# A change to a kernel

A Trainium2 kernel in Tile. Each change is traced through the code before it is run; then its result is given, and at the end why.

## The inputs

From the reference program:

~~~python
D_MODEL = 1024
BATCH = 1
SEQ = 1024
DEPTH = 2
DEC_BATCH = 8
DEC_SEQ = 4
PAST_LEN = 1024
PAGE_SIZE = 128
N_SSM = (DEPTH + 1) // 2
N_ATT = DEPTH // 2
NORM_EPS = 1e-5
D_FF = 4 * D_MODEL
NEG_INF = -1e30
S5_WIDTH = D_MODEL // 2
S5_GROUP = 16
S5_GROUPS = S5_WIDTH // S5_GROUP
S5_STATE = 64
SSD_INNER = D_MODEL
SSD_HEAD_DIM = 64
SSD_HEADS = SSD_INNER // SSD_HEAD_DIM
SSD_STATE = 128
SSD_GROUPS = 4
SSD_CONV = 4
SSD_CONV_DIM = SSD_INNER + 2 * SSD_GROUPS * SSD_STATE
SSD_CHUNK = 128
MIX_EVEN = S5_WIDTH + SSD_INNER
IN_EVEN = S5_WIDTH + SSD_INNER + SSD_CONV_DIM + SSD_HEADS
N_HEADS = 16
HEAD_DIM = D_MODEL // N_HEADS
N_KV = 2
HEADS_PER_KV = N_HEADS // N_KV
KV_W = N_KV * HEAD_DIM
ROPE_DIM = HEAD_DIM // 4
ROPE_THETA = 500000.0
ATT_SCALE = HEAD_DIM ** -0.5
CMP_LEN = 32
CMP_STRIDE = 16
CMP_HIDDEN = 2 * HEAD_DIM
SEL_LEN = 64
SEL_TOPK = 16
FORCE_BONUS = 1e4
WINDOW = 512
ATT_QBLOCK = 128
SEL_QBLOCK = 64
IN_ODD = N_HEADS * HEAD_DIM + 6 * KV_W + 3 * N_HEADS
~~~

## The kernel

This version passes the check below. Parts that the changes do not touch are left out, as marked.

~~~python
from contextlib import ExitStack
import numpy as np
import concourse.bass as bass
import concourse.tile as tile
from concourse import mybir
F32 = mybir.dt.float32
F32R = mybir.dt.float32r
BF = mybir.dt.bfloat16
I32 = mybir.dt.int32
AF = mybir.ActivationFunctionType
OP = mybir.AluOpType
AX = mybir.AxisListType
PSUM = bass.MemoryType.PSUM
D = 1024
TP = 1024
NB, NS = 8, 4
TS = NB * NS
NT = TP + TS
CH = 352
KD = D // 128
SLOT = NT
EPS = 1e-5
# ... lines 23 to 32 left out
    tri_s = np.zeros((128, 32)); tri_s[:32] = same & (s[:, None] <= s[None, :])
# ... lines 34 to 158 left out
def build(nc, tc, ins, outs, dbg=None):
# ... lines 160 to 162 left out
def merge(main, side):
    n, m, j = len(main), len(side), 0
    for i, f in enumerate(main):
        f()
        while j < m and (j + 1) * n <= (i + 1) * m:
            side[j]()
            j += 1
    while j < m:
        side[j]()
        j += 1
def _build(ctx, nc, tc, ins, outs, dbg):
# ... lines 174 to 176 left out
    def new_phase(name):
# ... lines 178 to 181 left out
        phase.append((e, e.enter_context(tc.tile_pool(name=name, bufs=1, reuse_waits="tile")),
                      e.enter_context(tc.tile_pool(name=name + "_ps", bufs=1, space=PSUM, reuse_waits="tile")), name))
    dp = ctx.enter_context(tc.tile_pool(name="dram", bufs=1, space=bass.MemoryType.DRAM))
    NSLOT = 25
    V, S, T = nc.vector, nc.scalar, nc.tensor
    cnt = [0]
    def slot(dt=F32, name="s"):
        cnt[0] += 1
        return sp.tile([128, SLOT], dt, name=f"{name}{cnt[0]}", tag="s", bufs=NSLOT)
# ... lines 191 to 193 left out
    def ptile(dt, name, tag, bufs, n=SLOT):
        cnt[0] += 1
        return phase[-1][1].tile([128, n], dt, name=f"{name}{cnt[0]}", tag=tag, bufs=bufs)
    XBUFS = {"l0": (8, 1088), "mlp": (10, SLOT), "att": (10, 1088)}
    def xslot(dt=F32, name="x"):
        return ptile(dt, name, "x", *XBUFS[phase[-1][3]])
# ... lines 200 to 202 left out
    def px(name="px"):
        cnt[0] += 1
        return phase[-1][2].tile([128, 512], F32, name=f"{name}{cnt[0]}", tag="px", bufs=3 if phase[-1][3] == "att" else 4)
    def mm():
        if phase[-1][3] != "att":
            cnt[0] += 1
            return phase[-1][2].tile([128, 512], F32, name=f"mm{cnt[0]}", tag="mm", bufs=4)
        if mmh:
            return mmh.pop()
        p = sc_t()
        mmh.append(p[:, 512:1024])
        return p[:, 0:512]
    def half(dt=F32, name="h"):
        cnt[0] += 1
        return sp.tile([128, 512], dt, name=f"{name}{cnt[0]}", tag="h", bufs=8)
    def const(name, shape, dt=F32, own=False):
        return (phase[-1][1] if own else cp).tile(shape, dt, name=name)
    _, coff = _consts()
    csb = const("csts", [128, ins["csts"].shape[1]])
    nc.scalar.dma_start(csb, ins["csts"])
    C = {k: csb[:, o:o + n] for k, (q, o, n) in coff.items() if q == "csts"}
    def more_consts(q):
        t = slot(F32, q)
        nc.scalar.dma_start(t[:, :ins[q].shape[1]], ins[q])
        C.update({k: t[:, o:o + n] for k, (p, o, n) in coff.items() if p == q})
    ident = C["ident"]
    def param(n, own=False):
        ap = ins[n]
        t = const("p_" + n, [128, ap.shape[1]], own=own)
        nc.scalar.dma_start(t, ap)
# ... lines 233 to 240 stand in the diff
    units += [(ins["w_ob"][j], 1024) for j in range(8)]
    U_MLP = [len(units), 0]
    def mlp_units(l):
        up = lambda j: (ins[f"w_up{l}"][j], 1024)
# ... lines 245 to 251 left out
    units += mlp_units(0)
    U_IO = len(units)
    units += [(ins["w_io256"][j], 1024) for j in range(8)] + [(ins["w_io272"][j], 1088) for j in range(6)]
    U_OO = len(units)
    units += [(ins["w_oo"][j], 1024) for j in range(8)]
# ... lines 257 to 274 stand in the diff
        hi, lo = hi or slot(F32R, name), slot(F32R, name)
        S.activation(hi[:, :NT], src[:, :NT], AF.Copy, scale=g)
        V.scalar_tensor_tensor(lo[:, :NT], src[:, :NT], g, hi[:, :NT].bitcast(F32), op0=OP.mult, op1=OP.subtract)
        return hi, lo
    def split1(src, name, al=slot):
        hi, lo = al(F32R, name), al(F32R, name)
# ... lines 281 to 283 left out
    def sq_acc(acc, src, first):
        if first:
            S.activation(acc[:, :NT], src, AF.Square)
        else:
            t = xslot(F32, "sq")
            S.activation(t[:, :NT], src, AF.Square)
            V.tensor_tensor(acc[:, :NT], acc[:, :NT], t[:, :NT], OP.add)
    def ms_tok(acc, name):
        p = px()
        for i in range(9):
            n = min(128, NT - i * 128)
            T.matmul(p[:n, i:i + 1], acc[:, i * 128:i * 128 + n], C["ones"][:, 0:1], start=True, stop=True)
        r = const(name, [128, 9])
        V.memset(r, 1.0)
        V.tensor_scalar(r[:, :8], p[:, :8], 1.0 / D, EPS, op0=OP.mult, op1=OP.add)
        V.tensor_scalar(r[:TS, 8:9], p[:TS, 8:9], 1.0 / D, EPS, op0=OP.mult, op1=OP.add)
        return r
    def bcast_tok(r, name, out=None):
        out = out or slot(F32, name)
        for q in range(3):
            p = px()
            for j in range(3):
                i = q * 3 + j
                T.transpose(p[:, j * 128:(j + 1) * 128], r[:, i:i + 1].to_broadcast([128, 128]), ident)
            n = min(384, NT - q * 384)
            S.copy(out[:, q * 384:q * 384 + n], p[:, :n])
        return out
    def rstd_of(r):
        S.activation(r, r, AF.Sqrt)
        V.reciprocal(r, r)
    def dense(ui, act, ks, evac, M=128, off=0, first=True, last=True):
        def chunk(c):
            def f():
# ... lines 317 to 319 left out
                hi, lo = hl[ui]
                p = mm()
                n = len(ks)
                for j, k in enumerate(ks):
                    xh, xl = act[k]
                    xh, xl = xh[:, c * CH:(c + 1) * CH], xl[:, c * CH:(c + 1) * CH]
                    wh, wl = (t[:, off + j * M:off + (j + 1) * M] for t in (hi, lo))
# ... lines 327 to 331 left out
                if c == 0 and first:
                    w_split(ui + 1)
                if c == 2 and first:
                    w_load(ui + 2)
                if c == 2 and last:
                    hl[ui] = None
# ... lines 338 to 360 stand in the diff
    glub = param("s5_glub", True)
    glut = param("s5_glu", True)
    s5k, s5t = slot(F32, "s5k"), slot(F32, "s5t")
    s5hp = s5k[:, 736:768]
    sgn = C["sgn"]
    are, aim = s5a[:, :GRP], s5a[:, GRP:]
# ... lines 367 to 373 left out
    def cmul(o_r, o_i, ar, ai, br, bi, t1, t2):
        V.tensor_tensor(t1, ar, br, OP.mult)
        V.tensor_tensor(t2, ai, bi, OP.mult)
        V.tensor_tensor(o_r, t1, t2, OP.subtract)
        V.tensor_tensor(t1, ar, bi, OP.mult)
        V.tensor_tensor(t2, ai, br, OP.mult)
        V.tensor_tensor(o_i, t1, t2, OP.add)
    Yt = slot(F32, "s5y")
# ... lines 382 to 387 stand in the diff
        V.tensor_tensor(q(2), aim, dtb, OP.mult)
        BIG = 12582912.0
# ... lines 390 to 396 stand in the diff
        V.scalar_tensor_tensor(q(4), q(3), -c3, q(4), op0=OP.mult, op1=OP.add)
        V.tensor_scalar(q(4), q(4), 3.141592, -3.141592, op0=OP.min, op1=OP.max)
        S.activation(q(5), q(4), AF.Sin)
        V.tensor_scalar(q(6), q(4), -1.0, None, op0=OP.mult)
        V.tensor_tensor(q(6), q(6), q(4), OP.max)
        V.tensor_scalar(q(6), q(6), -1.0, float(np.pi / 2), op0=OP.mult, op1=OP.add)
# ... lines 403 to 417 left out
        V.tensor_scalar(q(14), pw(0, 1), 1.0, None, op0=OP.subtract)
# ... lines 419 to 430 left out
    def s5_bbar():
# ... lines 432 to 442 left out
        V.tensor_tensor(Y2, Y2, t, OP.subtract)
    s5x = slot(F32, "s5x")
# ... lines 445 to 454 stand in the diff
    z_d = dp.tile([8, 128, NT], F32, name="z_d")
# ... lines 456 to 465 stand in the diff
        def evac(c, p):
            if c == 0:
                U[j] = slot(F32, "u")
# ... lines 469 to 481 stand in the diff
        def evac(c, p):
# ... lines 483 to 492 stand in the diff
        g0 = 8 * j
        v3 = lambda t, a, n: t[:, :a * n].rearrange("p (a n) -> p a n", n=n)
        def prep1():
            ca = ptile(F32, "CA", "big", 2, 1152)
# ... lines 497 to 504 left out
        def prep2():
# ... lines 506 to 508 left out
            r = half(F32, "R")
            S.copy(r[:, :128], p[:, :128])
            p2 = px()
            T.transpose(p2[:, :128], r[:, :128], ident)
            S.copy(r[:, 128:240], p2[:, :112])
            V.scalar_tensor_tensor(r[:, 240:256], C["eye16"], d5[:, j:j + 1], p2[:, 112:128], op0=OP.mult, op1=OP.add)
# ... lines 515 to 521 stand in the diff
            st["T"] = tv
        def prep3():
            w, t = slot(F32, "WT"), slot(F32, "WTt")
            shp = lambda z: z[:, :1024].rearrange("p (g t c) -> p g t c", t=8, c=16)
            for q, (o, y) in enumerate(((w, Y1), (t, Y2))):
                V.tensor_tensor(shp(o), y[:, g0:g0 + 8, None, :].to_broadcast([128, 8, 8, 16]),
# ... lines 528 to 535 left out
        def tables():
# ... lines 537 to 564 left out
            S.activation(si[:, :1024], si[:, :1024], AF.Copy, scale=sgn)
            st["cos"], st["sin"] = v3(co, 8, 128), v3(si, 8, 128)
        def load_u():
# ... lines 568 to 575 stand in the diff
                nc.sync.dma_start(Ut[t * 16:(t + 1) * 16, :, 8:136], ud[t])
            for s in range(4):
                nc.sync.dma_start(Ut[s * 16:(s + 1) * 16, :, 0:8], usd[s])
                nc.sync.dma_start(Uw[64 + s * 16:80 + s * 16], usd[s])
            st["U"], st["Uw"] = Ut, Uw
# ... lines 581 to 587 stand in the diff
            for i in range(8):
                T.matmul(p[:, i * 8:(i + 1) * 8], st["W"][:, i, :], st["Uw"][:, i, :], start=True, stop=True)
            S.copy(wn[:, :64], p[:, :64])
# ... lines 591 to 614 left out
        def states():
# ... lines 616 to 619 left out
            H = xslot(F32, "H")
            h0 = st["h0"]
# ... lines 622 to 628 stand in the diff
            V.tensor_tensor(t1, h0[:, 1], pw(1, 4, slice(g0, g0 + 8))[:, :, None].to_broadcast([128, 8, 8]), OP.mult)
            V.tensor_tensor(o, h0[:, 0], pw(0, 4, slice(g0, g0 + 8))[:, :, None].to_broadcast([128, 8, 8]), OP.mult)
            V.tensor_tensor(o, o, v3(st["wn"], 8, 8), OP.add)
            V.scalar_tensor_tensor(t1, t1, sgn, o, op0=OP.mult, op1=OP.subtract)
            V.tensor_scalar(o, t1, -1.0, None, op0=OP.mult)
            nc.sync.dma_start(outs["s5_s"][:, g0 * 8:g0 * 8 + 64], st["wn"][:, 256:320])
            st["H"] = Hv
        def out(i0, n):
# ... lines 637 to 643 left out
            S.copy(st["Y"][:, i0:i0 + n, :], p[:, :n * 136].rearrange("p (g n) -> p g n", n=136))
        def store():
            yd = ya_d[j].rearrange("(g e) t n -> t e g n", e=16)
            for t in range(8):
                nc.sync.dma_start(yd[7 - t], st["Y"][t * 16:(t + 1) * 16])
# ... lines 649 to 748 stand in the diff
            V.memset(xp[:, 0:3], 0.0)
            V.tensor_copy(xs[:, :, 0:3], convs[:, n])
            V.tensor_copy(convo[:, n, 0:3], xp[:, 1024:1027])
            V.tensor_copy(convo[:, n, 3:27].rearrange("p (b k) -> p b k", k=3), xs[:, :, 4:7])
            XC[n] = a = slot(F32, "xc")
            asm = a[:, TP:NT].rearrange("p (b s) -> p b s", s=NS)
            cw = lambda k: convw[:, 4 * n + k:4 * n + k + 1]
            S.activation(a[:, :TP], xp[:, 0:TP], AF.Identity, scale=cw(0), bias=convb[:, n:n + 1])
            S.activation(asm, xs[:, :, 0:NS], AF.Identity, scale=cw(0), bias=convb[:, n:n + 1])
            for k in range(1, 4):
# ... lines 759 to 771 stand in the diff
            return XC[4 * g + 2 + o]
        h4 = slice(4 * g, 4 * g + 4)
# ... lines 774 to 779 left out
        def load(q):
            cb = xslot(F32, "csb")
# ... lines 782 to 785 left out
        def stage_a(q):
# ... lines 787 to 790 left out
            cb = st["csb", q]
            e = xslot(F32, "E")
# ... lines 793 to 801 stand in the diff
                cc = slice((2 * q + c) * 128, (2 * q + c + 1) * 128)
                T.matmul(p[:, c * 128:(c + 1) * 128], bl(0)[:, cc], bl(1)[:, cc], start=True, stop=True)
            for c in range(2):
                cc = slice((2 * q + c) * 128, (2 * q + c + 1) * 128)
                T.transpose(p[:, 256 + c * 128:256 + (c + 1) * 128], bl(0)[:, cc], ident)
            cbm, bt = half(F32, "cbm"), None
# ... lines 808 to 811 left out
            for c in range(2):
                cc = slice((2 * q + c) * 128, (2 * q + c + 1) * 128)
                for i in range(2):
                    T.transpose(p[:, c * 256 + i * 128:c * 256 + (i + 1) * 128], x(i)[:, cc], ident)
            xd = xslot(F32, "xd")
            xv = lambda o: xd[:, o:o + 512].rearrange("p (c h d) -> p c h d", c=2, h=4)
            V.tensor_tensor(xv(0), p.rearrange("p (c h d) -> p c h d", c=2, h=4),
                            DTT[:, 2 * q:2 * q + 2, h4, None].to_broadcast([128, 2, 4, 64]), OP.mult)
            V.tensor_tensor(xv(512), xv(0), DEC[:, 2 * q:2 * q + 2, h4, None].to_broadcast([128, 2, 4, 64]), OP.mult)
            st[q] = (v(e), v(cb), cbm, xd)
# ... lines 822 to 829 stand in the diff
            for c in range(2):
                T.matmul(p[:, c * 256:(c + 1) * 256], cbm[:, 256 + c * 128:256 + (c + 1) * 128],
                         xd[:, 512 + c * 256:512 + (c + 1) * 256], start=True, stop=True)
# ... lines 833 to 839 stand in the diff
                    V.tensor_tensor(s.rearrange("p (h d) -> p h d", h=4), st["S", n].rearrange("p (h d) -> p h d", h=4),
                                    DCB[:, n, h4, None].to_broadcast([128, 4, 64]), OP.mult)
                    V.tensor_tensor(s, s, p[:, c * 256:(c + 1) * 256], OP.add)
                st["S", n + 1] = s
            if q == 3:
                nc.sync.dma_start(outs["ssd_p"][:, g * 256:(g + 1) * 256], st["S", 8])
        def stage_c(q):
            e, cs, cbm, xd = st[q]
# ... lines 848 to 868 left out
        def samp_a():
            cb = half(F32, "csbs")
# ... lines 871 to 882 left out
            cbm, e = w[:TS, 0:32], w[:TS, 32:160].rearrange("p (h l) -> p h l", h=4)
            V.tensor_tensor(cbm, p[:TS, 0:32], C["tri_s"][:TS], OP.mult)
# ... lines 885 to 898 left out
        def samp_b():
# ... lines 900 to 916 left out
        def samp_c(i):
# ... lines 918 to 929 left out
        def fin(i):
            if not yacc:
                yacc[0] = slot(F32, "yacc")
                sq_acc(yacc[0], YB[2 * g + i][:, :NT], True)
            else:
                sq_acc(yacc[0], YB[2 * g + i][:, :NT], False)
            if g < 3:
# ... lines 937 to 952 stand in the diff
    def load_ya(j):
        y, o = xslot(F32, "ya"), slot(F32, "yo")
        nc.sync.dma_start(y[:, :1088].rearrange("p (t n) -> p t n", t=8), ya_d[j])
        w = half(F32, "glu")
# ... lines 957 to 975 left out
    def oa_unit(d):
        def evac(c, p):
            if c == 0:
                ACC[d] = slot(F32, "acc")
                nc.sync.dma_start(ACC[d][:, :NT], ins["xT"][d])
            a = ACC[d][:, c * CH:(c + 1) * CH]
            V.tensor_tensor(a, a, p[:, :CH], OP.add)
# ... lines 983 to 985 left out
    main = []
# ... lines 987 to 1006 left out
    def ob_unit(d):
        def evac(c, p):
            a = ACC[d][:, c * CH:(c + 1) * CH]
            t = half(F32, "ot")
            V.tensor_tensor(t[:, :CH], p[:, :CH], rBs[:, c * CH:(c + 1) * CH], OP.mult)
            V.tensor_tensor(a, a, t[:, :CH], OP.add)
            if c == 2:
                resid(d, ACC[d], g_mlp[:, d:d + 1], X1, acc1, res_d[0])
                ACC[d] = None
# ... lines 1016 to 1023 left out
    def mlp(l, X, acc, finish):
        st = {"u": U_MLP[l], "H": {}, "Y": {}}
# ... lines 1026 to 1029 left out
        def up(f):
            b = {}
            def evac(c, p):
                if c == 0:
                    st["H"][f % 4, f // 4] = xslot(F32R, "hh"), xslot(F32R, "hl")
                hi, lo = (t[:, c * CH:(c + 1) * CH] for t in st["H"][f % 4, f // 4])
                t, h = half(F32, "rl"), half(F32, "h")
                S.activation(t[:, :CH], p[:, :CH], AF.Relu)
                V.tensor_tensor(h[:, :CH], t[:, :CH], p[:, :CH], OP.mult)
                S.copy(hi, h[:, :CH])
                V.tensor_tensor(lo, h[:, :CH], hi.bitcast(F32), OP.subtract)
# ... lines 1041 to 1043 left out
        def down(G, d):
            def evac(c, p):
                cc = slice(c * CH, (c + 1) * CH)
# ... lines 1047 to 1055 left out
                res = half(F32, "res")
# ... lines 1057 to 1101 left out
    V.tensor_scalar(rq, r2, 0.125, None, op0=OP.mult)
# ... lines 1103 to 1123 left out
    def tok_block(ui, N, o, tt, evac):
        m = 128 if tt < 8 else TS
        def f():
            p = mm()
            for h in range(2):
                hi, lo = hl[ui + h]
                for j in range(4):
                    xh, xl = (t[:, tt * 128:tt * 128 + m] for t in X2[4 * h + j])
                    wh, wl = (t[:, j * N:(j + 1) * N] for t in (hi, lo))
                    T.matmul(p[:m, :N], xh, wh, start=(h == 0 and j == 0), stop=False)
                    T.matmul(p[:m, :N], xh, wl, start=False, stop=False)
                    T.matmul(p[:m, :N], xl, wh, start=False, stop=(h == 1 and j == 3))
            evac(tt, m, p)
        return f
    def kv_block(b):
        H = {}
# ... lines 1140 to 1188 left out
            def f():
                cl[tt]()
                post(tt - 1)
# ... lines 1192 to 1194 left out
        def evac(tt, m, p):
            q = half(F32, "q")[:, :256]
            q4 = q[:m].rearrange("p (h d) -> p h d", d=64)
            S.activation(q4, p[:m, :256].rearrange("p (h d) -> p h d", d=64), AF.Copy, scale=rq[:m, tt:tt + 1])
            rope(q4[:, :, 0:8], q4[:, :, 8:16], tt, [m, 4, 8], m)
            if tt < 8:
                nc.sync.dma_start(q_d[tt][:, b * 256:(b + 1) * 256], q)
            else:
                nc.sync.dma_start(qs_d.rearrange("p (h g d) -> p g h d", h=8, g=2)[:, b // 2, 4 * (b % 2):4 * (b % 2) + 4], q4)
# ... lines 1204 to 1247 left out
        st = {"XT": []}
# ... lines 1249 to 1324 left out
        st = {}
# ... lines 1326 to 1370 left out
        st = {"k": {}}
# ... lines 1372 to 1509 left out
    F = lambda f, *a: (lambda: f(*a))
# ... lines 1511 to 1547 left out
    def s_stage(g, qb, a):
        lo = 0 if a == 0 else max(0, qb - 4)
# ... lines 1550 to 1575 left out
        def norm(h):
            P = PP[g, qb, a, h]
            gc = (g * 8 + h) * 3 + 1 + a
            V.reciprocal(b["s"][:, h:h + 1], b["s"][:, h:h + 1])
            V.tensor_scalar(P, P, b["s"][:, h:h + 1], GT[:, qb, gc:gc + 1], op0=OP.mult, op1=OP.mult)
        def head(h):
            def f():
                scores(h)
                if h:
# ... lines 1585 to 1591 stand in the diff
            def f():
                t = [None] * 2
                for i in range(2):
                    t[i] = ptile(F32, "PT", "pt", 4, 512)
# ... lines 1596 to 1603 stand in the diff
                        del PP[g, qb, a, h]
            return f
        def pv(kb):
            def f():
                if a == 0 and kb == 0:
                    cnt[0] += 1; PV[g, qb] = phase[-1][2].tile([128, 512], F32, name=f"pv{cnt[0]}", tag="pv", bufs=1)
                v = VC[kb // 4][:, (kb % 4) * 256 + a * 128 + g * 64:(kb % 4) * 256 + a * 128 + g * 64 + 64]
                t = PTS.pop((g, qb, a, kb))
                for i in range(2):
                    T.matmul(PV[g, qb][i * 64:(i + 1) * 64, :], v, t[i],
                             start=(a == 0 and kb == 0), stop=False)
# ... lines 1615 to 1661 left out
    F = lambda f, *a: (lambda: f(*a))
# ... lines 1663 to 1679 left out
    for n, (g, qb, a) in enumerate(seq):
# ... lines 1681 to 1689 left out
        if a == 1:
            c1, tail = c_stage(g, qb)
            cur += c1
        body = []
        merge([F(body.append, f) for f in cur], [F(body.append, f) for f in prev])
# ... lines 1695 to 1704 left out
    OH = []
    for k in range(8):
        OH.append((xslot(F32R, "oh"), slot(F32R, "ol")))
    for c in range(3):
        for k in range(8):
            o = half(F32, "ok")[:, :CH]
            hi, lo = (t[:, c * CH:(c + 1) * CH] for t in OH[k])
# ... lines 1712 to 1716 left out
    def oo_unit(d):
        def evac(c, p):
            if c == 0:
                ACC[d] = slot(F32, "acc")
                nc.sync.dma_start(ACC[d][:, :NT], res_d[1][d])
            a = ACC[d][:, c * CH:(c + 1) * CH]
            V.tensor_tensor(a, a, p[:, :CH], OP.add)
            if c == 2:
                resid(d, ACC[d], g_mlp[:, 8 + d:9 + d], X3, acc3, res_d[2])
                ACC[d] = None
# ... lines 1727 to 1751 left out
def kernel(**inputs):
    import concourse.bacc as bacc
    from concourse.bass_utils import run_bass_kernel_spmd
    a = _prep(inputs)
    a.update(_consts()[0])
# ... lines 1757 to 1763 stand in the diff
    A = np.ascontiguousarray
    y = o["yT"].reshape(D, NT).T
    corder = []
    for g in range(4):
        corder += [2 * g, 2 * g + 1, 8 + g, 12 + g]
    cv = np.empty((16, 128, 27), np.float32)
# ... lines 1770 to 1781 left out
~~~

## The check

Each version is built for the chip and then run in the instruction-level simulator with its race detector on. The run must end, and the outputs must be finite and agree with the reference within bounds. A version can fail by a data race, a semaphore race, a deadlock, NaN or inf, wrong values, a read of memory that it has not written, or a refusal by the build. The simulator fills memory that was never written with NaN and refuses most reads of bytes that still belong to an earlier tile. Tile gives a tile its slot at its first write; tiles of one tag take their slots in the order in which the code first writes them, while other ready work may be reordered; a deadlock over slots is found when the kernel is built.

## Change 1, to the kernel above

~~~diff
--- before.py
+++ after.py
@@ -233,8 +233,10 @@
         return t
     g_even = param("norm_mix_even")
     units = [(ins["w_in_e"][j], 1024) for j in range(12)]
+    SPILL = 4
+    units += [(ins["w_in_e"][j], 1024) for j in range(12, 12 + SPILL)]
     units += [(ins["w_dt"], 128)]
-    units += [(ins["w_in_e"][j], 1024) for j in range(12, 28)]
+    units += [(ins["w_in_e"][j], 1024) for j in range(12 + SPILL, 28)]
     U_OA = len(units)
     units += [(ins["w_oa"][j], 512) for j in range(8)]
     U_OB = len(units)
@@ -257,18 +259,20 @@
     U_MLP[1] = len(units)
     units += mlp_units(1)
     raw, hl = {}, {}
+    AHEAD = 300
     def w_load(i):
         if i < len(units) and i not in raw:
             ap, n = units[i]
             raw[i] = wslot(F32, "wr", "w", 2)
-            nc.sync.dma_start(raw[i][:, :n], ap)
+            (nc.gpsimd if 2 <= i < U_OB else nc.sync).dma_start(raw[i][:, :n], ap)
     def w_split(i, al=None):
         if i < len(units) and i not in hl:
             w_load(i)
             n = units[i][1]
             hi, lo = (al(F32R, "wx") if al else wslot(F32R, "wh", "wh", 4) for _ in range(2))
-            S.copy(hi[:, :n], raw[i][:, :n])
-            V.tensor_tensor(lo[:, :n], raw[i][:, :n], hi[:, :n].bitcast(F32), OP.subtract)
+            with tc.high_priority(offset=AHEAD):
+                S.copy(hi[:, :n], raw[i][:, :n])
+                V.tensor_tensor(lo[:, :n], raw[i][:, :n], hi[:, :n].bitcast(F32), OP.subtract)
             hl[i] = (hi, lo)
             raw[i] = None
     def split(src, g, name, hi=None):
@@ -338,23 +342,41 @@
             return f
         return [chunk(c) for c in range(3)]
     new_phase("l0")
-    w_load(0)
-    xa = []
-    acc = slot(F32, "acc")
-    for k in range(KD):
-        x = slot(F32, "x")
-        nc.sync.dma_start(x[:, :NT], ins["xT"][k])
-        sq_acc(acc, x[:, :NT], k == 0)
-        xa.append(split(x, g_even[:, k:k + 1], "xa"))
-        if k == 0:
-            w_split(0)
-            w_load(1)
-    r0 = ms_tok(acc, "r0")
-    rstd_of(r0)
-    rB = bcast_tok(r0, "rB")
-    s5a = param("s5_a", True)
     dtb = const("s5_dt", [128, GRP], own=True)
     nc.scalar.dma_start(dtb, ins["s5_log_dt"].to_broadcast([128, GRP]))
+    dtbias = const("dtbias", [128, 16], own=True)
+    nc.scalar.dma_start(dtbias, ins["ssd_dt_bias"].to_broadcast([128, 16]))
+    ssda = const("ssda", [128, 16], own=True)
+    nc.scalar.dma_start(ssda, ins["ssd_a_log"].to_broadcast([128, 16]))
+    xa = [(slot(F32R, "xh"), slot(F32R, "xl")) for _ in range(KD)]
+    xr = [slot(F32, "x") for _ in range(KD)]
+    for c in range(3):
+        cc = slice(c * CH, (c + 1) * CH)
+        for k in range(KD):
+            nc.sync.dma_start(xr[k][:, cc], ins["xT"][k][:, cc])
+            if c == 0 and k == 3:
+                w_load(0)
+        if c == 0:
+            w_load(1)
+    for c in range(3):
+        cc = slice(c * CH, (c + 1) * CH)
+        p = px()
+        for k in range(KD):
+            sq = half(F32, "sq")
+            S.activation(sq[:, :CH], xr[k][:, cc], AF.Square)
+            T.matmul(p[:, :CH], C["ones"], sq[:, :CH], start=(k == 0), stop=(k == KD - 1))
+        rB = half(F32, "rB")[:, :CH]
+        V.tensor_scalar(rB, p[:, :CH], 1.0 / D, EPS, op0=OP.mult, op1=OP.add)
+        S.activation(rB, rB, AF.Sqrt)
+        V.reciprocal(rB, rB)
+        if c == 0:
+            w_split(0)
+        for k in range(KD):
+            hi, lo = (t[:, cc] for t in xa[k])
+            V.scalar_tensor_tensor(xr[k][:, cc], xr[k][:, cc], g_even[:, k:k + 1], rB, op0=OP.mult, op1=OP.mult)
+            S.copy(hi, xr[k][:, cc])
+            V.tensor_tensor(lo, xr[k][:, cc], hi.bitcast(F32), OP.subtract)
+    s5a = param("s5_a", True)
     b_raw = slot(F32, "s5b")
     nc.scalar.dma_start(b_raw[:, :1024], ins["s5_b"])
     d5 = param("s5_d", True)
@@ -382,6 +404,7 @@
     def s5_scalars():
         q = lambda i: sc[:, i, :]
         S.activation(dtb, dtb, AF.Exp)
+        S.activation(ssda, ssda, AF.Exp)
         V.tensor_tensor(q(0), are, dtb, OP.mult)
         S.activation(q(1), q(0), AF.Exp)
         S.activation(RHO, q(0), AF.Exp, scale=8.0)
@@ -390,7 +413,7 @@
         V.tensor_scalar(q(3), q(2), float(1 / (2 * np.pi)), BIG, op0=OP.mult, op1=OP.add)
         V.tensor_scalar(q(3), q(3), BIG, None, op0=OP.subtract)
         c1 = 6.28125
-        c2 = float(np.float32(2 * np.pi - c1).view(np.int32) & ~0xFFF) if False else 0.0019350051879882812
+        c2 = 0.0019350051879882812
         c3 = float(2 * np.pi - c1 - c2)
         V.scalar_tensor_tensor(q(4), q(3), -c1, q(2), op0=OP.mult, op1=OP.add)
         V.scalar_tensor_tensor(q(4), q(3), -c2, q(4), op0=OP.mult, op1=OP.add)
@@ -445,10 +468,11 @@
     nc.scalar.dma_start(s5x[:, :1024], ins["s5_c"])
     X1 = s5x[:, :512].rearrange("p (g e) -> p g e", e=16)
     X2 = s5x[:, 512:1024].rearrange("p (g e) -> p g e", e=16)
-    s5_scalars()
-    s5_bbar()
-    V.tensor_scalar(s5x[:, :512], s5x[:, :512], sgn, None, op0=OP.mult)
-    V.tensor_scalar(s5x[:, 512:1024], s5x[:, 512:1024], -1.0, None, op0=OP.mult)
+    def s5_start():
+        s5_scalars()
+        s5_bbar()
+        V.tensor_scalar(s5x[:, :512], s5x[:, :512], sgn, None, op0=OP.mult)
+        V.tensor_scalar(s5x[:, 512:1024], s5x[:, 512:1024], -1.0, None, op0=OP.mult)
     u_d = dp.tile([4, 128, 8, 128], F32, name="u_d")
     us_d = dp.tile([4, 128, NS, NB], F32, name="us_d")
     ya_d = dp.tile([4, 128, 8, 136], F32, name="ya_d")
@@ -456,10 +480,9 @@
     rt_d = dp.tile([4, 128, 128], F32, name="rt_d")
     def scaled(c, p, out_p, out_s, M=128):
         n = min(CH, TP - c * CH)
-        V.tensor_tensor(out_p(c * CH, n), p[:M, :n], rB[:M, c * CH:c * CH + n], OP.mult)
+        S.copy(out_p(c * CH, n), p[:M, :n])
         if n < CH:
-            V.tensor_tensor(out_s, p[:M, n:CH].rearrange("p (b s) -> p b s", s=NS),
-                            rB[:M, TP:NT].rearrange("p (b s) -> p b s", s=NS), OP.mult)
+            S.copy(out_s, p[:M, n:CH].rearrange("p (b s) -> p b s", s=NS))
     main = []
     U = {}
     def u_unit(j):
@@ -469,13 +492,11 @@
             ut = U[j][:, :1024].rearrange("p (t n) -> p n t", t=8)
             us = U[j][:, 1024:1056].rearrange("p (s b) -> p b s", s=NS)
             n = min(CH, TP - c * CH)
-            V.tensor_tensor(ut[:, c * CH // 8:(c * CH + n) // 8, :], p[:, :n].rearrange("p (n t) -> p n t", t=8),
-                            rB[:, c * CH:c * CH + n].rearrange("p (n t) -> p n t", t=8), OP.mult)
+            S.copy(ut[:, c * CH // 8:(c * CH + n) // 8, :], p[:, :n].rearrange("p (n t) -> p n t", t=8))
             if n < CH:
-                V.tensor_tensor(us, p[:, n:CH].rearrange("p (b s) -> p b s", s=NS),
-                                rB[:, TP:NT].rearrange("p (b s) -> p b s", s=NS), OP.mult)
-                nc.sync.dma_start(u_d[j], U[j][:, :1024].rearrange("p (t n) -> p t n", t=8))
-                nc.sync.dma_start(us_d[j], U[j][:, 1024:1056].rearrange("p (s b) -> p s b", s=NS))
+                S.copy(us, p[:, n:CH].rearrange("p (b s) -> p b s", s=NS))
+                nc.scalar.dma_start(u_d[j], U[j][:, :1024].rearrange("p (t n) -> p t n", t=8))
+                nc.scalar.dma_start(us_d[j], U[j][:, 1024:1056].rearrange("p (s b) -> p s b", s=NS))
         return dense(j, xa, range(KD), evac)
     zt = {}
     def z_unit(i):
@@ -483,10 +504,9 @@
             if c == 0:
                 zt[i] = slot(F32, "z")
             z = zt[i]
-            V.tensor_tensor(z[:, c * CH:(c + 1) * CH], p[:, :CH], rB[:, c * CH:(c + 1) * CH], OP.mult)
+            S.activation(z[:, c * CH:(c + 1) * CH], p[:, :CH], AF.Silu)
             if c == 2:
-                S.activation(z[:, :NT], z[:, :NT], AF.Silu)
-                nc.sync.dma_start(z_d[i], z[:, :NT])
+                nc.scalar.dma_start(z_d[i], z[:, :NT])
         return dense(4 + i, xa, range(KD), evac)
     def s5_batch(j):
         st = {}
@@ -515,7 +535,7 @@
             nc.sync.dma_start(rt_d[j], r[:, 128:256])
             Tl = slot(F32, "Tl")
             tv = v3(Tl, 8, 128)
-            nc.gpsimd.memset(Tl[:, :1024], 0.0)
+            V.memset(Tl[:, :1024], 0.0)
             for t in range(8):
                 nc.sync.dma_start(tv[t * 16:(t + 1) * 16, :, 0:128 - t * 16],
                                   rt_d[j].rearrange("(g c) n -> c g n", c=16)[:, :, t * 16:128])
@@ -568,8 +588,8 @@
             u0, u1 = xslot(F32, "U"), half(F32, "Us")
             Ut = v3(u0, 8, 136)
             Uw = v3(u1, 8, 8)
-            nc.gpsimd.memset(Ut[64:128, :, 0:8], 0.0)
-            nc.gpsimd.memset(Uw[0:64], 0.0)
+            V.memset(Ut[64:128, :, 0:8], 0.0)
+            V.memset(Uw[0:64], 0.0)
             ud = u_d[j].rearrange("(g c) t n -> t c g n", c=16)
             usd = us_d[j].rearrange("(g c) s b -> s c g b", c=16)
             for t in range(8):
@@ -581,7 +601,7 @@
         def w_mm():
             w, ws = xslot(F32, "w"), xslot(F32, "wsw")
             wn = half(F32, "wn")
-            nc.scalar.dma_start(wn[:, 128:256].rearrange("p (a n) -> p a n", a=2), ins["s5_h0"][:, :, g0 * 8:g0 * 8 + 64])
+            nc.sync.dma_start(wn[:, 128:256].rearrange("p (a n) -> p a n", a=2), ins["s5_h0"][:, :, g0 * 8:g0 * 8 + 64])
             h0 = wn[:, 128:256].rearrange("p (a g b) -> p a g b", a=2, b=NB)
             st["h0"] = h0
             p = px()
@@ -622,7 +642,7 @@
             Hv = v3(H, 8, 136)
             V.tensor_tensor(Hv[:, :, 9:136], v3(g, 8, 128)[:, :, 0:127], v3(gs, 8, 128)[:, :, 0:127], OP.subtract)
             V.tensor_tensor(s5hp[:, g0:g0 + 8], v3(g, 8, 128)[:, :, 127], v3(gs, 8, 128)[:, :, 127], OP.subtract)
-            nc.gpsimd.memset(Hv[:, :, 8:9], 0.0)
+            V.memset(Hv[:, :, 8:9], 0.0)
             V.tensor_copy(Hv[:, :, 0:8], h0[:, 0])
             t1 = v3(st["wn"][:, 64:], 8, 8)
             o = v3(st["wn"][:, 256:], 8, 8)
@@ -649,100 +669,20 @@
         pre = [prep1, prep2, prep3, tables]
         run = [load_u, w_mm, scan, states, lambda: out(0, 3), lambda: out(3, 3), lambda: out(6, 2), store]
         return pre, run
-    side = []
-    for j in range(4):
-        pre, run = s5_batch(j)
-        side += pre + run
-    for j in range(4):
-        main += u_unit(j)
-    m1 = main
-    main = []
-    for i in range(8):
-        main += z_unit(i)
-    merge(m1, [])
-    merge(main, side)
-    nc.sync.dma_start(outs["s5_p"], s5hp)
     convw, convb, d_ssd, g_ssd = (param(n, True) for n in ("conv_w", "conv_b", "ssd_d", "ssd_norm"))
-    cvt = ptile(F32, "cvt", "big", 2, 1152)
+    cvt = ptile(F32, "cvt", "cvt", 1, 816)
     convs = cvt[:, :384].rearrange("p (t b k) -> p t b k", t=16, b=NB)
     convo = cvt[:, 384:816].rearrange("p (t k) -> p t k", t=16)
-    nc.scalar.dma_start(cvt[:, :384], ins["conv_s"])
-    dtbias = const("dtbias", [128, 16], own=True)
-    nc.scalar.dma_start(dtbias, ins["ssd_dt_bias"].to_broadcast([128, 16]))
-    ssda = const("ssda", [128, 16], own=True)
-    nc.scalar.dma_start(ssda, ins["ssd_a_log"].to_broadcast([128, 16]))
-    cs_d = dp.tile([128, 128], F32, name="cs_d")
-    css_d = dp.tile([16, 32], F32, name="css_d")
-    res_d = [dp.tile([8, 128, NT], F32, name=f"res{i}") for i in range(3)]
-    dtr, dtw = xslot(F32, "dtr"), xslot(F32, "dtw")
-    dts = ptile(F32, "dts", "big", 2, 1152)
-    DTT, CS, DEC = (dts[:, i * 144:(i + 1) * 144].rearrange("p (c h) -> p c h", h=16) for i in range(3))
-    DCB, DCS = (dts[:, 432 + i * 128:560 + i * 128].rearrange("p (c h) -> p c h", h=16) for i in range(2))
-    def dt_evac(c, p):
-        V.tensor_tensor(dtr[:16, c * CH:(c + 1) * CH], p[:16, :CH], rB[:16, c * CH:(c + 1) * CH], OP.mult)
-    def dt_math():
-        p = px()
-        for i in range(9):
-            n = min(128, NT - i * 128)
-            T.transpose(p[:n, i * 16:(i + 1) * 16], dtr[:16, i * 128:i * 128 + n], ident[:16, :16])
-        V.memset(DTT, 0.0)
-        V.tensor_tensor(DTT[:, :8], p[:, :128].rearrange("p (c h) -> p c h", h=16),
-                        dtbias[:, None, :].to_broadcast([128, 8, 16]), OP.add)
-        V.tensor_tensor(DTT[:TS, 8], p[:TS, 128:144], dtbias[:TS], OP.add)
-        x = DTT.rearrange("p c h -> p (c h)")
-        e, s, s2, q = (dtw[:, i * 144:(i + 1) * 144] for i in range(4))
-        V.tensor_scalar(e, x, -1.0, None, op0=OP.mult)
-        V.tensor_tensor(e, e, x, OP.min)
-        S.activation(e, e, AF.Exp)
-        V.tensor_scalar(s, e, 2.0, None, op0=OP.add)
-        V.reciprocal(s, s)
-        V.tensor_tensor(s, s, e, OP.mult)
-        V.tensor_tensor(s2, s, s, OP.mult)
-        V.tensor_scalar(q, s2, 1.0 / 17, None, op0=OP.mult)
-        for k in (15, 13, 11, 9, 7, 5, 3):
-            V.scalar_tensor_tensor(q, q, 1.0 / k, s2, op0=OP.add, op1=OP.mult)
-        V.scalar_tensor_tensor(q, q, 1.0, s, op0=OP.add, op1=OP.mult)
-        V.tensor_scalar(x, x, 0.0, None, op0=OP.max)
-        V.scalar_tensor_tensor(x, q, 2.0, x, op0=OP.mult, op1=OP.add)
-        S.activation(ssda, ssda, AF.Exp)
-        adt = dtw[:, 576:720].rearrange("p (c h) -> p c h", h=16)
-        V.scalar_tensor_tensor(adt, DTT, -1.0, ssda[:, None, :].to_broadcast([128, 9, 16]), op0=OP.mult, op1=OP.mult)
-        af = adt.rearrange("p c h -> p (c h)")
-        p = px()
-        T.matmul(p[:, :128], C["tri"], af[:, :128], start=True, stop=True)
-        T.matmul(p[:TS, 128:144], C["tri_s"][:TS], af[:TS, 128:144], start=True, stop=True)
-        T.matmul(p[:, 256:384], C["ones"], af[:, :128], start=True, stop=True)
-        T.matmul(p[:TS, 384:400], C["blk_s"][:TS], af[:TS, 128:144], start=True, stop=True)
-        V.memset(CS, 0.0)
-        V.memset(DEC, 0.0)
-        cf, df = CS.rearrange("p c h -> p (c h)"), DEC.rearrange("p c h -> p (c h)")
-        V.tensor_copy(cf[:, :128], p[:, :128])
-        V.tensor_copy(cf[:TS, 128:144], p[:TS, 128:144])
-        V.tensor_tensor(df[:, :128], p[:, 256:384], cf[:, :128], OP.subtract)
-        V.tensor_tensor(df[:TS, 128:144], p[:TS, 384:400], cf[:TS, 128:144], OP.subtract)
-        S.activation(df, df, AF.Exp)
-        S.activation(DCB.rearrange("p c h -> p (c h)"), p[:, 256:384], AF.Exp)
-        am = dtw[:TS, 720:848].rearrange("p (b h) -> p b h", h=16)
-        V.tensor_tensor(am, adt[:TS, 8:9, :].to_broadcast([TS, NB, 16]),
-                        C["bmask"][:TS, :, None].to_broadcast([TS, NB, 16]), OP.mult)
-        p2 = px()
-        T.matmul(p2[:, :128], C["ones"][:TS], am.rearrange("p b h -> p (b h)"), start=True, stop=True)
-        T.transpose(p2[:, 128:256], cf[:, :128], ident)
-        T.transpose(p2[:16, 256:288], cf[:TS, 128:144], ident[:TS, :TS])
-        S.activation(DCS.rearrange("p b h -> p (b h)"), p2[:, :128], AF.Exp)
-        ct = half(F32, "csT")
-        V.tensor_copy(ct[:, :128], p2[:, 128:256])
-        V.tensor_copy(ct[:16, 128:160], p2[:16, 256:288])
-        nc.sync.dma_start(cs_d, ct[:, :128])
-        nc.sync.dma_start(css_d, ct[:16, 128:160])
+    nc.sync.dma_start(cvt[:, :384], ins["conv_s"])
+    xc_d = dp.tile([SPILL, 128, NT], F32, name="xc_d")
     XC = {}
     def conv_unit(ui, n):
         st = {}
         def evac(c, p):
             if c == 0:
-                st["x"] = xslot(F32, "xp")
+                st["x"], st["s"] = slot(F32, "xp"), half(F32, "xps")
             xp = st["x"]
-            xs = xp[:, 1027:1083].rearrange("p (b k) -> p b k", k=7)
+            xs = st["s"][:, :56].rearrange("p (b k) -> p b k", k=7)
             scaled(c, p, lambda a, m: xp[:, 3 + a:3 + a + m], xs[:, :, 3:7])
             if c < 2:
                 return
@@ -759,13 +699,122 @@
                 V.scalar_tensor_tensor(a[:, :TP], xp[:, k:k + TP], cw(k), a[:, :TP], op0=OP.mult, op1=OP.add)
                 V.scalar_tensor_tensor(asm, xs[:, :, k:k + NS], cw(k), asm, op0=OP.mult, op1=OP.add)
             S.activation(a[:, :NT], a[:, :NT], AF.Silu)
+            if n < SPILL:
+                nc.scalar.dma_start(xc_d[n], a[:, :NT])
+                XC[n] = None
         return dense(ui, xa, range(KD), evac)
+    side = []
+    for j in range(4):
+        pre, run = s5_batch(j)
+        side += pre + run
+    for j in range(4):
+        main += u_unit(j)
+    m1 = main
+    main = []
+    for i in range(8):
+        main += z_unit(i)
+    merge(m1, [s5_start])
+    for k in range(SPILL):
+        main += conv_unit(12 + k, k)
+    merge(main, side)
+    nc.sync.dma_start(outs["s5_p"], s5hp)
+    cs_d = dp.tile([128, 128], F32, name="cs_d")
+    css_d = dp.tile([16, 32], F32, name="css_d")
+    res_d = [dp.tile([8, 128, NT], F32, name=f"res{i}") for i in range(3)]
+    DTR, dtw = [], []
+    dts = ptile(F32, "dts", "big", 2, 1152)
+    DTT, CS, DEC = (dts[:, i * 144:(i + 1) * 144].rearrange("p (c h) -> p c h", h=16) for i in range(3))
+    NCS = dts[:, 688:816].rearrange("p (c h) -> p c h", h=16)
+    DCB, DCS = (dts[:, 432 + i * 128:560 + i * 128].rearrange("p (c h) -> p c h", h=16) for i in range(2))
+    def dt_unit(ui):
+        def chunk(c):
+            def f():
+                if c == 0:
+                    w_split(ui)
+                hi, lo = hl[ui]
+                n = min(384, NT - 384 * c)
+                p = mm()
+                for k in range(KD):
+                    xh, xl = (t[:, c * 384:c * 384 + n] for t in xa[k])
+                    wh, wl = (t[:, k * 16:(k + 1) * 16] for t in (hi, lo))
+                    T.matmul(p[:16, :n], wh, xh, start=(k == 0), stop=False)
+                    T.matmul(p[:16, :n], wh, xl, start=False, stop=False)
+                    T.matmul(p[:16, :n], wl, xh, start=False, stop=(k == KD - 1))
+                DTR.append(half(F32, "dtr"))
+                S.copy(DTR[c][:16, :n], p[:16, :n])
+                if c == 0:
+                    w_split(ui + 1)
+                    w_load(ui + 2)
+                if c == 2:
+                    hl[ui] = None
+            return f
+        return [chunk(c) for c in range(3)]
+    def dt_math():
+        p = px()
+        for i in range(9):
+            n = min(128, NT - i * 128)
+            T.transpose(p[:n, i * 16:(i + 1) * 16], DTR[i // 3][:16, i % 3 * 128:i % 3 * 128 + n], ident[:16, :16])
+        dtw.extend((half(F32, "dtw"), half(F32, "dtw")))
+        V.memset(DTT, 0.0)
+        V.tensor_tensor(DTT[:, :8], p[:, :128].rearrange("p (c h) -> p c h", h=16),
+                        dtbias[:, None, :].to_broadcast([128, 8, 16]), OP.add)
+        V.tensor_tensor(DTT[:TS, 8], p[:TS, 128:144], dtbias[:TS], OP.add)
+        x = DTT.rearrange("p c h -> p (c h)")
+        e, s, s2 = (dtw[0][:, i * 144:(i + 1) * 144] for i in range(3))
+        q = dtw[1][:, :144]
+        V.tensor_scalar(e, x, -1.0, None, op0=OP.mult)
+        V.tensor_tensor(e, e, x, OP.min)
+        S.activation(e, e, AF.Exp)
+        V.tensor_scalar(s, e, 2.0, None, op0=OP.add)
+        V.reciprocal(s, s)
+        V.tensor_tensor(s, s, e, OP.mult)
+        V.tensor_tensor(s2, s, s, OP.mult)
+        V.tensor_scalar(q, s2, 1.0 / 17, None, op0=OP.mult)
+        for k in (15, 13, 11, 9, 7, 5, 3):
+            V.scalar_tensor_tensor(q, q, 1.0 / k, s2, op0=OP.add, op1=OP.mult)
+        V.scalar_tensor_tensor(q, q, 1.0, s, op0=OP.add, op1=OP.mult)
+        V.tensor_scalar(x, x, 0.0, None, op0=OP.max)
+        V.scalar_tensor_tensor(x, q, 2.0, x, op0=OP.mult, op1=OP.add)
+        adt = dtw[1][:, 144:288].rearrange("p (c h) -> p c h", h=16)
+        V.scalar_tensor_tensor(adt, DTT, -1.0, ssda[:, None, :].to_broadcast([128, 9, 16]), op0=OP.mult, op1=OP.mult)
+        af = adt.rearrange("p c h -> p (c h)")
+        p = px()
+        T.matmul(p[:, :128], C["tri"], af[:, :128], start=True, stop=True)
+        T.matmul(p[:TS, 128:144], C["tri_s"][:TS], af[:TS, 128:144], start=True, stop=True)
+        T.matmul(p[:, 256:384], C["ones"], af[:, :128], start=True, stop=True)
+        T.matmul(p[:TS, 384:400], C["blk_s"][:TS], af[:TS, 128:144], start=True, stop=True)
+        V.memset(CS, 0.0)
+        V.memset(DEC, 0.0)
+        cf, df = CS.rearrange("p c h -> p (c h)"), DEC.rearrange("p c h -> p (c h)")
+        V.tensor_copy(cf[:, :128], p[:, :128])
+        V.tensor_scalar(NCS.rearrange("p c h -> p (c h)"), p[:, :128], -1.0, None, op0=OP.mult)
+        V.tensor_copy(cf[:TS, 128:144], p[:TS, 128:144])
+        V.tensor_tensor(df[:, :128], p[:, 256:384], cf[:, :128], OP.subtract)
+        V.tensor_tensor(df[:TS, 128:144], p[:TS, 384:400], cf[:TS, 128:144], OP.subtract)
+        S.activation(df, df, AF.Exp)
+        S.activation(DCB.rearrange("p c h -> p (c h)"), p[:, 256:384], AF.Exp)
+        am = dtw[1][:TS, 288:416].rearrange("p (b h) -> p b h", h=16)
+        V.tensor_tensor(am, adt[:TS, 8:9, :].to_broadcast([TS, NB, 16]),
+                        C["bmask"][:TS, :, None].to_broadcast([TS, NB, 16]), OP.mult)
+        p2 = px()
+        T.matmul(p2[:, :128], C["ones"][:TS], am.rearrange("p b h -> p (b h)"), start=True, stop=True)
+        T.transpose(p2[:, 128:256], cf[:, :128], ident)
+        T.transpose(p2[:16, 256:288], cf[:TS, 128:144], ident[:TS, :TS])
+        S.activation(DCS.rearrange("p b h -> p (b h)"), p2[:, :128], AF.Exp)
+        ct = half(F32, "csT")
+        V.tensor_copy(ct[:, :128], p2[:, 128:256])
+        V.tensor_copy(ct[:16, 128:160], p2[:16, 256:288])
+        nc.sync.dma_start(cs_d, ct[:, :128])
+        nc.sync.dma_start(css_d, ct[:16, 128:160])
     YB = {}
     yacc = {}
     yb_d = dp.tile([6, 128, NT], F32, name="yb_d")
     def ssd_group(g):
         st = {}
-        xt = [XC.get(4 * g), XC.get(4 * g + 1)]
+        def load_xc():
+            for k in range(4 * g, min(4 * g + 4, SPILL)):
+                XC[k] = slot(F32, "xc")
+                nc.sync.dma_start(XC[k][:, :NT], xc_d[k])
         def x(i):
             return XC[4 * g + i]
         def bl(o):
@@ -793,9 +842,7 @@
             v = lambda t: t[:, :1024].rearrange("p (c h l) -> p c h l", c=2, h=4)
             for c in range(2):
                 for h in range(4):
-                    V.tensor_scalar(v(e)[:, c, h], v(cb)[:, c, h], CS[:, 2 * q + c, 4 * g + h:4 * g + h + 1], 0.0,
-                                    op0=OP.subtract, op1=OP.min)
-            S.activation(e[:, :1024], e[:, :1024], AF.Exp)
+                    S.activation(v(e)[:, c, h], v(cb)[:, c, h], AF.Exp, bias=NCS[:, 2 * q + c, 4 * g + h:4 * g + h + 1])
             S.activation(cb[:, :1024], cb[:, :1024], AF.Exp)
             p = px()
             for c in range(2):
@@ -822,8 +869,9 @@
         def stage_b(q):
             e, cs, cbm, xd = st[q]
             cl = slice(256 * q, 256 * q + 256)
-            V.tensor_tensor(e, e, cbm[:, :256].rearrange("p (c l) -> p c l", c=2)[:, :, None, :].to_broadcast([128, 2, 4, 128]),
-                            OP.mult)
+            for c in range(2):
+                V.scalar_tensor_tensor(e[:, c], e[:, c], 1.0, cbm[:, None, c * 128:(c + 1) * 128].to_broadcast([128, 4, 128]),
+                                       op0=OP.min, op1=OP.mult)
             V.tensor_tensor(cs, cs, bl(1)[:, cl].rearrange("p (c l) -> p c l", c=2)[:, :, None, :]
                             .to_broadcast([128, 2, 4, 128]), OP.mult)
             p = px()
@@ -833,7 +881,7 @@
             for c in range(2):
                 n = 2 * q + c
                 cnt[0] += 1
-                s = ptile(F32, "S", "st", 5, 256)
+                s = ptile(F32, "S", "st", 4, 256)
                 if n == 0:
                     V.tensor_copy(s, p[:, :256])
                 else:
@@ -937,16 +985,17 @@
                 nc.sync.dma_start(yb_d[2 * g + i], YB[2 * g + i][:, :NT])
                 YB[2 * g + i] = None
         F = lambda f, *a: (lambda: f(*a))
-        return [F(samp_a), F(samp_b), F(samp_c, 0), F(samp_c, 1), start, F(stage_a, 0), F(stage_a, 1), F(stage_b, 0),
+        return [F(load_xc), F(samp_a), F(samp_b), F(samp_c, 0), F(samp_c, 1), start, F(stage_a, 0), F(stage_a, 1), F(stage_b, 0),
                 F(stage_c, 0), F(stage_a, 2), F(stage_b, 1), F(stage_c, 1), F(stage_a, 3), F(stage_b, 2), F(stage_c, 2),
                 F(stage_b, 3), F(stage_c, 3), F(fin, 0), F(fin, 1)]
-    for f in dense(12, xa, range(KD), dt_evac, M=16):
+    for f in dt_unit(12 + SPILL):
         f()
     side = [dt_math]
     for g in range(4):
         main = []
         for k in range(4):
-            main += conv_unit(13 + 4 * g + k, 4 * g + k)
+            if 4 * g + k >= SPILL:
+                main += conv_unit(13 + 4 * g + k, 4 * g + k)
         merge(main, side)
         side = ssd_group(g)
     YA = []
@@ -1585,7 +1634,6 @@
                     norm(h - 1)
             return f
         return [head(h) for h in range(8)], lambda: norm(7)
-    evn = [0]
     def v_stage(g, qb, a):
         lo = 0 if a == 0 else max(0, qb - 4)
         def tr(kb):
@@ -1596,8 +1644,7 @@
                     p = px()
                     for h in range(4):
                         T.transpose(p[:, h * 128:(h + 1) * 128], PP[g, qb, a, 4 * i + h][:, (kb - lo) * 128:(kb - lo + 1) * 128], ident)
-                    evn[0] += 1
-                    (V.tensor_copy if evn[0] % 4 == 0 else S.copy)(t[i], p)
+                    S.copy(t[i], p)
                 PTS[g, qb, a, kb] = t
                 if kb == qb:
                     for h in range(8):
@@ -1757,7 +1804,7 @@
     nc = bacc.Bacc("TRN2", target_bir_lowering=False, num_devices=1)
     ins = {k: nc.dram_tensor("i_" + k, v.shape, mybir.dt.from_np(v.dtype), kind="ExternalInput").ap() for k, v in a.items()}
     outs = {k: nc.dram_tensor("o_" + k, v, F32, kind="ExternalOutput").ap() for k, v in _OUTS.items()}
-    with tile.TileContext(nc) as tc:
+    with tile.TileContext(nc, schedule_with_timeline_sim=True) as tc:
         build(nc, tc, ins, outs)
     r = run_bass_kernel_spmd(nc, [{"i_" + k: v for k, v in a.items()}], core_ids=[0])
     o = {k: np.asarray(r.results[0]["o_" + k]) for k in _OUTS}
~~~

### Trace

1. Hunks in order.
   - Unit list: four `w_in_e` units move ahead of `w_dt`.
   - `w_load` issues from gpsimd for 2 <= i < U_OB. The `w_split` copies get raised priority.
   - Prologue: x is normalised before its split (tags `s`, `h`, `px`). `dtb`, `dtbias` and `ssda` load early.
   - `ssda` Exp moves to `s5_scalars`, which moves into `s5_start`.
   - Evacuations in `scaled`, `u_unit` and `z_unit` drop `rB`. Some stores go to the scalar queue, gpsimd memsets go to V, and the `wn` load goes to sync.
   - `cvt` gets its own tag. `xp` moves from tag `x` to `s`, and its sample part to `h`.
   - Four conv results spill to `xc_d` and return in `load_xc`.
   - `dt_unit` is new, `dtr`/`dtw` become halves, and `NCS` is new in `dts`.
   - `stage_a`/`stage_b` move the clamp past the Exp. Tag `st` goes from 5 to 4.
   - `v_stage` copies on S. TileContext gets `schedule_with_timeline_sim`.

2. Unit indices. u = 0..3, z = 4..11, conv 0..3 = 12..15 (`conv_unit(12 + k, k)`), `w_dt` = 16 (`dt_unit(12 + SPILL)`), conv 4 = 13+4 = 17, last 13+15 = 28. Unit 17 is `w_in_e[16]`, which unit 17 also was before, for n = 4. Unit 12 is `w_in_e[12]`, as conv 0 had. `U_OA` stays 29.

3. Weight slots around dt. Unit 15, c=0, splits 16; c=2 loads 17. `dt_unit` c=0 splits 17 and loads 18; `w` has 2 buffers, and 16 and 17 have been read by their splits. `wh` has 4: units 16 and 17 hold them, and unit 15 set `hl[15]` to None after its last matmul. Unit 17 then splits 18 after 16 is finished. Could the raised priority put a split ahead of the evacuation that its slot release needs? The release depends on earlier matmuls, and only ready work is reordered, so the copy cannot precede them. The gpsimd load is F32 to F32, into SBUF, without transpose; legal for SWDGE.

4. Prologue slots. First writes: eight `xr` by DMA, then sixteen `xa`, 24 of 25. `b_raw` makes 25; later tiles take the `xr` slots, whose last readers are all in the loop. Columns: c=0 is 0:352, c=1 is 352:704, c=2 is 704:1056 = NT; both loads and splits cover them all.

5. Normalisation. `C["ones"]` as a 128 x 128 stationary operand puts the sum over partitions on every output partition; eight matmuls, start at k=0 and stop at k=7, 352 columns, one bank. `rB` = 1/sqrt(sum/D + EPS). `xr` becomes x·g·rB before the hi/lo split, so each product already carries the per-token factor. The removed multiplications in u, z, conv and dt match exactly that factor. Silu on each z chunk equals Silu on the whole row. No shown line still reads the old `rB` or `r0`.

6. `s5_start` timing. `merge(m1, [s5_start])` has n=12, m=1: the condition 12 <= i+1 holds at i=11, after all u chunks and before `merge(main, side)`, where `prep1` reads the tables. `ssda` is loaded by DMA before its Exp, and its reader `dt_math` comes later; one Exp was removed and one added.

7. Conv buffers. `xp` holds 3 + 1024 = 1027 columns in 1056. `xs` is 56 columns of `xps`, first written at c=2: columns 3:7 by `scaled`, 0:3 from `convs`. Taps k=1..3 read `xp[:, k:k+1024]`, up to 1027, all written. `cvt` is loaded before the merge, and `cvt[:, 384:816]` stays within 816.

8. Spill. Conv n<4 stores `a[:, :NT]` to `xc_d[n]` and sets `XC[n] = None`. `load_xc` heads `ssd_group(0)`, so `x(i)` and `bl(o)`, which look up `XC` when called, find new tiles. The DRAM tile comes from a Tile pool, so the store/load dependency between the two queues is tracked by completion, which the Trainium skill's DMA page requires ("Two DMAs through the same engine are not ordered"). For g=0 `main` is empty: `merge([], [dt_math])` skips the for loop and the second while runs `dt_math`. For g>=1 `range(4*g, 4)` is empty.

9. Tag `s` in the S5 merge. Formerly `rB` and one z lived beside the side work. Now `rB` is gone; a conv holds one `xp`, and at its c=2 also one `xc`. That second slot is needed only between side items and is released by its own store. Two for two: no higher.

10. Tag `s` in the SSD merge, 12 main items against 20 side items. Held by the printed lines: `xa` 16, `yacc` 1, group g four.
    - i=2: +xp +xc = 23.
    - i=8: xc0, xc1, xp, xc2: 16+1+4+4 = 25 by the printed lines.
    - i=9: xc0..2 and a new xp: 25 by the same lines. Only 15 side items have run.
    - i=11: floor(11·20/12) = 18 side items are done, which includes `stage_c(3)` (index 17). B and C are free: 16+1+2+4+1 = 24.
    
    The old code held 16+rB+yacc+4+3 = 25 at i=8, so hidden stages cannot have kept a further `s` slot there. Does the added list entry delay `stage_c(3)` past i=11? It does not: 18·12 = 216 <= 220.

11. `dt_unit`. Chunks are 384, 384, 288. Transpose i=8 reads `DTR[2]` columns 256:288, which is the end of 288. Weights `k*16` cover 128 columns. Operands are [128,16] and [128,n], output 16 partitions. Halves: 3 `DTR` + 2 `dtw` + `csT` = 6 of 8. `dtw[0]` uses 432 columns, `dtw[1]` 416.

12. `dts` layout. DTT/CS/DEC 0:432, DCB 432:560, DCS 560:688, NCS 688:816: disjoint. NCS is written from `p[:, :128]` times -1 before any `stage_a`. The bias is a [128,1] SBUF slice, columns 2q+c up to 7: in range.

13. Clamp. Formerly exp(min(cb-CS, 0)); now min(exp(cb-CS), 1), the same by monotonicity. Can the Exp reach inf for masked pairs? It can if the decay in a chunk exceeds about 88; then `op0=OP.min` with 1.0 yields 1 before the multiplication by the masked 0, so no NaN arises and the output stays finite. The decay size depends on inputs not printed. `cb` is overwritten by its own Exp only after the eight reads, a tracked dependency. The broadcast `cbm[:, None, ...]` is [128,4,128], matching `e[:, c]`.

14. Tag `st` with 4. b0 makes S1, S2; c0 reads S1; b1 makes S3, S4 with S2 live: 3. b3: S6, S7, S8: 3. S8 waiting for its DMA can coexist with the next group's first tile. Four suffice; other users, if any, are in left-out lines.

15. Space. The new `cvt` adds 3264 bytes and `st` gives back 1024; net growth is 2240 bytes per partition. The full total cannot be formed, since several parameter widths and the `w` tag size are left out. The visible large tags (25·4224, 8·2048, 8·4352, 2·4608, 4·1024, `cvt`) come to 173376 bytes before weights and constants.

16. Remaining places. V memsets at partitions 64 and 0 cover the same bytes as before, and V may write SBUF. `v_stage` copies PSUM to SBUF on S, legal, and `evn` has no other shown use. The timeline argument alters ordering only as far as the code shows; its workings are not printed.

17. Weighing. No fault was found on the printed lines. The riskiest new access is `xp` in tag `s`, at 25 by the printed lines in the SSD merge; it likely closes by the freed `rB` slot. Second is the unclamped Exp, closed by `op0=OP.min`. Residual risk lies in the SBUF total and in left-out lines. The forecast is that the version passes.

Verdict before the run: it passes the check (chance of passing: 77 in 100).

### Result

The version produced NaN or inf.

~~~text
NonfiniteError: dt.float32@csb357_3167_set+128:[[1088, 128], [1, 128]]_acted has 1217 nonfinite elements, 7.427978515625%
~~~

## Trying a fix

The message names the input of an activation: 128 elements at offset 128 of each 1088-column row of a `csb` tile, so c=0, h=1 of `stage_a`. Of its 128 x 128 = 16384 results, 1217 are nonfinite, which is 7.428 percent. Change 1 replaced the subtract with `op0=OP.subtract, op1=OP.min` by `S.activation(..., AF.Exp, bias=NCS...)`. `CS` falls along a chunk, so above the causal diagonal cb-CS is positive; past about 88 its Exp is inf. Step 13 saw this overflow but took the `OP.min` in `stage_b` as a cure. The check refuses the activation result itself, before that line runs. The repair has to bound the argument before the Exp. Taking min(cb, CS) first does so and leaves the subtraction on S through `NCS`. The second Exp, of `cb` itself, takes sums of negative terms.

~~~diff
--- before.py
+++ after.py
@@ -841,7 +841,8 @@
             e = xslot(F32, "E")
             v = lambda t: t[:, :1024].rearrange("p (c h l) -> p c h l", c=2, h=4)
+            V.tensor_tensor(v(e), v(cb), CS[:, 2 * q:2 * q + 2, h4, None].to_broadcast([128, 2, 4, 128]), OP.min)
             for c in range(2):
                 for h in range(4):
-                    S.activation(v(e)[:, c, h], v(cb)[:, c, h], AF.Exp, bias=NCS[:, 2 * q + c, 4 * g + h:4 * g + h + 1])
+                    S.activation(v(e)[:, c, h], v(e)[:, c, h], AF.Exp, bias=NCS[:, 2 * q + c, 4 * g + h:4 * g + h + 1])
             S.activation(cb[:, :1024], cb[:, :1024], AF.Exp)
             p = px()
~~~

Every Exp argument becomes min(cb, CS) - CS, which is at most 0, so its result lies between 0 and 1 and the later `OP.min` changes nothing. The values equal the former clamped ones. The patch takes no new tile or slot; `e` is written by V and then updated in place by S, a tracked dependency. The broadcast follows the form used for `DTT`. What remains is a fault in later groups or phases that this stop hid. Chance of passing: 82 in 100.

The patched version passed the check.

The run confirms that bounding the argument before Exp cures the fault; the patched version was not run on a chip. The subtraction stays on S through `NCS`. The patch puts one `V.tensor_tensor` min over 1024 columns into each `stage_a`, where the base kernel had eight `V.tensor_scalar` over the same columns. In `stage_b`, `op0=OP.min` with 1.0 is now redundant. The other hunks passed together, none tested alone. The body of `load` and the lines that mask `cbm` are left out, so that `cb` holds the values of `CS` along its columns, and that the overflowing pairs are the masked ones, is inferred from the printed lines.

## Why change 1 failed

The deciding rule is the check's: NaN or inf fails a version, and the run shows that an inf in an activation's result counts even where a later instruction would bound it. Before the change, `op1=OP.min` with 0.0 stood ahead of the Exp and kept every result at or below 1.

On a chip (not run) inf or a large finite value would both become 1 under the min, as in the base kernel, so likely only the checker objects. The ScalarE page of the Trainium skill gives exp of +Inf as +Inf.

The trace in hindsight. Step 13 went wrong. It asked "Can the Exp reach inf for masked pairs?", answered that it can above about 88, then closed on "`op0=OP.min` with 1.0 yields 1". That assumed that only later values matter, although the check lists "NaN or inf" among the failures and the text does not exempt intermediates. Step 17 repeated the closure.

The printed code showed the danger: the removed `V.tensor_scalar(... op0=OP.subtract, op1=OP.min)` held the bound before Exp, and nothing in the change put another there. The input magnitudes are not printed, so the overflow was a strong risk rather than a certainty; an intermediate bound had been lost all the same. The patched version puts it back.

Step 10's 25 at i=8, by the printed lines, holds for the overlaps with groups 1 and 2. In the overlap with group 0, `yacc` is first made in `fin(0)`, side index 18, so by that step's own count this merge holds 24 at i=8.

Step 15's net growth of 2240 bytes leaves out the [128, 9] constant `r0`, 36 bytes of F32 per partition, which the prologue no longer makes.

To carry over. When a clamp moves from before an Exp to after it, make sure that the Exp's argument stays below the overflow, at about 88, over all elements, those later masked included: equal final values do not keep the intermediate finite, and this check fails an inf on the way.
